# A change to a kernel

A Trainium2 kernel in raw Bass. Each change is traced through the code before it is run; then its result is given, and at the end why.

## The inputs

From the reference program:

~~~python
D_MODEL = 1024
BATCH = 1
SEQ = 256
DEPTH = 1
N_MEM = 256
SSD_EXPAND = 2
D_INNER = SSD_EXPAND * D_MODEL
SSD_HEAD_DIM = 64
SSD_HEADS = D_INNER // SSD_HEAD_DIM
SSD_GROUPS = 4
SSD_STATE = 128
CONV_WIDTH = 4
SSD_CHUNK = 128
XBC_DIM = D_INNER + 2 * SSD_GROUPS * SSD_STATE
MLA_HEADS = 16
QK_NOPE_DIM = 64
QK_ROPE_DIM = 32
QK_HEAD_DIM = QK_NOPE_DIM + QK_ROPE_DIM
V_HEAD_DIM = 64
Q_LORA_RANK = 384
KV_LORA_RANK = 256
ROPE_THETA = 10000.0
Q_BLOCK = 128
XA_HEADS = 4
XA_HEAD_DIM = D_MODEL // XA_HEADS
N_EXPERT_GROUPS = 4
EXPERTS_PER_GROUP = 8
N_EXPERTS = N_EXPERT_GROUPS * EXPERTS_PER_GROUP
TOP_K = 2
D_EXPERT = 256
RMS_EPS = 1e-6
IN_SPLITS = (D_INNER, XBC_DIM, SSD_HEADS, Q_LORA_RANK, KV_LORA_RANK, QK_ROPE_DIM, D_MODEL, D_MODEL)
IN_PROJ_DIM = D_INNER + XBC_DIM + SSD_HEADS + Q_LORA_RANK + KV_LORA_RANK + QK_ROPE_DIM + 2 * D_MODEL
PLE_DIM = 256
MIX_WIDTH = D_MODEL
HG_WIDTH = D_MODEL // 2
HG_HEADS = 4
HG_DK = HG_WIDTH // HG_HEADS
HG_CHUNK = 64
def setup_inputs(seed=0):
    out = dict(first_inputs(seed))
    for name, value in second_inputs(seed + 1).items():
        if name != "x":
            out[name + "_2"] = value
    return out
def setup_inputs(seed=0):
    import zlib
    import numpy as np
    out = dict(_drawn_inputs(seed))
    spreads = {}
    factors = {'ssd_norm': 3.183,
     'q_a_norm': 8.0,
     'kv_a_norm': 4.364,
     'norm_xattn': 5.792,
     'norm_mem': 3.575,
     'b_router_group': 22.523,
     'b_router_expert': 25.839,
     'hg_out_norm_2': 2.814,
     'norm_moe': 6.75,
     'sb_out_norm_2': 2.807}
    for name, (base, spread) in spreads.items():
        noise = np.random.default_rng([zlib.crc32(name.encode()), seed]).standard_normal(out[name].shape)
        drawn = base * np.exp(spread * noise) if base else spread * noise
        out[name] = jnp.asarray(drawn.astype(out[name].dtype))
    for name, factor in factors.items():
        out[name] = (out[name] * factor).astype(out[name].dtype)
    return out
~~~

## The kernel

This version passes the check below. Parts that the changes do not touch are left out, as marked.

~~~python
import numpy as np
import concourse.bass as bass
from concourse import mybir
F32 = mybir.dt.float32
F32R = mybir.dt.float32r
I32 = mybir.dt.int32
U8 = mybir.dt.uint8
ALU = mybir.AluOpType
ACT = mybir.ActivationFunctionType
AX = mybir.AxisListType
KB = 1024
NEG = -1.0e30
EPS = 1e-6
NRAW = 4
NSPL = 3
PIECE = 2048
CAP = 64
def flat(x):
    if x is None:
        return []
    if isinstance(x, list):
        return [t for y in x for t in flat(y)]
    return [x]
class Prog:
    ENGINES = ("pe", "act", "dve", "pool", "sp")
    def __init__(self, part):
        self.part = part
        self.q = {e: [] for e in self.ENGINES}
        self.held = {e: [] for e in self.ENGINES}
        self.count = {}
    def put(self, e, fn, after, chain=True):
        waits = flat(after) + self.held[e]
        self.held[e] = []
        if chain and e in ("act", "dve", "pool") and self.q[e]:
            waits.append((e, len(self.q[e]) - 1, self.part))
        self.q[e].append((fn, waits, None))
        return e, len(self.q[e]) - 1, self.part
    def dma(self, out, in_, sem, after=None, eng="sp"):
        waits = flat(after) + self.held[eng]
        self.held[eng] = []
        self.count[sem] = self.count.get(sem, 0) + 16
        self.q[eng].append((lambda e: e.dma_start(out, in_), waits, sem))
        return "dma", sem, self.count[sem]
    def last(self):
        return [(e, len(self.q[e]) - 1, self.part) for e in ("pe", "act", "dve", "pool") if self.q[e]]
    def barrier(self):
        for e in ("pe", "act", "dve", "pool"):
            self.held[e] += [t for t in self.last() if t[0] != e]
    def act(self, out, in_, func, after=None, chain=True, **kw):
        return self.put("act", lambda e: e.activation(out, in_, func, **kw), after, chain)
    def tt(self, out, a, b, op, after=None, chain=True):
        return self.put("dve", lambda e: e.tensor_tensor(out, a, b, op), after, chain)
    def ts(self, out, a, s1, s2, op0, op1=None, after=None):
        if op1 is None:
            return self.put("dve", lambda e: e.tensor_scalar(out, a, s1, None, op0), after)
        return self.put("dve", lambda e: e.tensor_scalar(out, a, s1, s2, op0, op1), after)
    def stt(self, out, a, s, b, op0, op1, after=None):
        return self.put("dve", lambda e: e.scalar_tensor_tensor(out=out, in0=a, scalar=s, in1=b, op0=op0, op1=op1), after)
    def red(self, out, a, op, after=None):
        return self.put("dve", lambda e: e.tensor_reduce(out, a, AX.X, op), after)
    def copy(self, out, a, after=None):
        return self.put("dve", lambda e: e.tensor_copy(out, a), after)
    def mm(self, out, lhsT, rhs, start=True, stop=True, after=None, loose=False):
        return self.put("pe", lambda e: e.matmul(out, lhsT, rhs, start=start, stop=stop, skip_group_check=loose), after)
    def tr(self, out, in_, ident, after=None):
        return self.put("pe", lambda e: e.transpose(out, in_, ident), after)
    def emit(self, nc, sems):
# ... lines 68 to 115 left out
    def __init__(self, P, raw, hi, lo, seq):
        self.P, self.raw, self.hi, self.lo, self.seq = P, raw, hi, lo, seq
        self.rec = []
        self.nload = self.nsplit = self.i = 0
        self.limit = len(seq) if seq is not None else 0
        self.split_tok, self.load_tok, self.free_tok = {}, {}, {}
    def _load(self, j):
        views, n = self.seq[j][:2]
        s = j % NRAW
        tok = None
        for off, a, b, v in views:
            dst = self.raw[s][:, off:off + a * b].rearrange("p (a b) -> p a b", a=a) if len(views) == 1 else None
            if dst is None:
                tot = sum(x[2] for x in views)
                dst = self.raw[s][:, 0:a * tot].rearrange("p (a b) -> p a b", a=a)[:, :, off:off + b]
            tok = self.P.dma(dst, v, f"w{s}", after=self.split_tok.get(j - NRAW))
        self.load_tok[j] = tok
    def _split(self, j):
        n, maps = self.seq[j][1:]
        s, d = j % NRAW, j % NSPL
        raw, hi, lo = self.raw[s], self.hi[d], self.lo[d]
        for dst, src in maps or [(lambda x: x[:, 0:n], lambda x: x[:, 0:n])]:
            t = self.P.act(dst(hi), src(raw), ACT.Copy, after=[self.load_tok[j], self.free_tok.get(j - NSPL)], chain=False)
            self.split_tok[j] = self.P.tt(dst(lo), src(raw), dst(hi).bitcast(F32), ALU.subtract,
                                          after=[t, self.load_tok[j], self.free_tok.get(j - NSPL)], chain=False)
    def ahead(self):
        while self.nsplit < self.limit and self.nsplit <= self.i + 2 and \
                (self.nsplit < NSPL or self.nsplit - NSPL in self.free_tok):
            while self.nload < len(self.seq) and self.nload <= self.nsplit:
                self._load(self.nload)
                self.nload += 1
            self._split(self.nsplit)
            self.nsplit += 1
        while self.nload < len(self.seq) and self.nload - NRAW < self.nsplit:
            self._load(self.nload)
            self.nload += 1
    def next(self, views, maps=None, out=None):
        kt, cols = views[0][1], sum(v[2] for v in views)
        n = kt * cols
        assert n <= PIECE
        self.rec.append((views, n, maps))
        if self.seq is None:
            i = self.i
            self.i += 1
            self.free_tok[i] = None
            d = 0
            tok = None
        else:
            i = self.i
            self.ahead()
            self.i += 1
            d = i % NSPL
            tok = self.split_tok[i]
        n = out or n
        assert n <= PIECE
        h = self.hi[d][:, 0:n].rearrange("p (a b) -> p a b", a=kt)
        l = self.lo[d][:, 0:n].rearrange("p (a b) -> p a b", a=kt)
        return h, l, tok, i
    def free(self, i, tok):
        self.free_tok[i] = tok
    def state(self):
        return self.nload, self.nsplit, self.i, dict(self.load_tok)
    def enter(self, P, state, limit):
        self.P, self.limit = P, limit
        self.nload, self.nsplit, self.i, load = state
        self.load_tok = dict(load)
        self.split_tok = {j: None for j in range(self.nsplit)}
        self.free_tok = {j: None for j in range(self.i)}
class Banks:
    def __init__(self, P, banks):
        self.P, self.banks, self.i = P, banks, 0
        self.tok = [None] * len(banks)
    def get(self, among=None):
        among = among or range(len(self.banks))
        among = list(among)
        b = among[self.i % len(among)]
        self.i += 1
        t, self.tok[b] = self.tok[b], None
        return b, self.banks[b], t
    def free(self, b, tok):
        self.tok[b] = flat(tok)
NCONST = 8
def constants():
    p = np.arange(128)
    ident = np.eye(128, dtype=np.float32)
# ... lines 201 to 216 left out
    for i in range(7):
        L = 2 << i
        same = (p[:, None] // L) == (p[None, :] // L)
        masks[:, i, :] = same & ((p[:, None] % L) < L // 2) & ((p[None, :] % L) >= L // 2)
    reset = np.tile((np.arange(1024) % 64 != 0).astype(np.float32)[None, :], (128, 1))
    slots = np.concatenate([np.tile(np.arange(256, dtype=np.float32)[None, :], (128, 1)),
                            (128 * np.arange(16)[None, :] + p[:, None]).astype(np.float32)], axis=1)
    return {"c_slots": slots, "c_mat": cst, "c_masks": masks.reshape(128, 7 * 128), "c_reset": reset}
def program(nc, I, out, parts, mem, seq, bounds, taps=None):
    P = parts["start"]
    W = Weights(P, mem["raw"], mem["hi"], mem["lo"], seq)
    W.limit = bounds[0]
    B = Banks(P, mem["ps"])
    ends = []
    def enter(name, state, limit, count):
        nonlocal P
        P = parts[name]
        P.count = dict(count)
        W.enter(P, state, limit)
        B.P = P
        B.tok = [None] * len(B.banks)
    def tap(name, ap, after):
        if taps is not None:
            t = P.dma(taps[name], ap, "taps", after=after)
            for e in ("pe", "act", "dve"):
                P.held[e].append(t)
    def kp(v, kt):
        return v.rearrange("(k p) n -> p k n", p=128)
    XUh, XUl, H, T8, T8b = mem["XUh"], mem["XUl"], mem["H"], mem["T8"], mem["T8b"]
    cst, ones = mem["cst"], mem["ones"]
    ident = cst[:, 0:128]
# ... lines 248 to 252 left out
    R = mem["R"]
# ... lines 254 to 298 left out
    for j in range(2):
        t_dsk = P.copy(dsk[64 * j:64 * j + 64, :],
                       d32[64 * j:64 * j + 64, :].rearrange("p (i two) -> p two i", two=2)[:, j, :], after=[t_c])
    def split(h, l, src, after):
        t = P.act(h, src, ACT.Copy, after=after)
        return P.tt(l, src, h.bitcast(F32), ALU.subtract, after=[t] + flat(after))
    def rstd(src, nt, D, after):
        sq = T8[:, 0:nt, :]
        t = P.act(sq, src[:, 0:nt, :], ACT.Square, after=after)
        b, ps, tf = B.get()
        for k in range(nt):
            tm = P.mm(ps[:, 0:256], ones[:, :], sq[:, k, :], k == 0, k == nt - 1, after=[t, tf, t_ones])
        r = mem["rs"]
        t = P.act(r[:, 0, :], ps[:, 0:256], ACT.Ln, after=[tm, t_eps], scale=1.0 / D, bias=epsc)
        B.free(b, t)
        t = P.act(r[:, 1, :], r[:, 0, :], ACT.Exp, scale=-0.5)
        return r[:, 1, :], t
    def norm(src, nt, D, gain, dst, after):
        r, t = rstd(src, nt, D, after)
        for k in range(nt):
            t2 = P.stt(dst[:, k, :], src[:, k, :], gain[:, k:k + 1], r, ALU.mult, ALU.mult, after=[t, after])
        return t2
    def norm_split(src, nt, D, gain, h, l, after):
        t = norm(src, nt, D, gain, T8b, after)
        return split(h, l, T8b[:, 0:nt, :], [t])
    def triple(ps, h, l, xh, xl, kt, first, last, after, k0=0, loose=False, hl=None):
        for k in range(kt):
            st, sp = first and k == 0, last and k == kt - 1
            P.mm(ps, h(k), xh(k), st, False, after=after, loose=loose)
            P.mm(ps, h(k), xl(k), False, False, loose=loose)
            t = P.mm(ps, l(k), xh(k), False, sp, loose=loose)
        return t
    def linear(w, c0, ncol, xh, xl, kt, ready, evac, k_cols=256):
        for c in range(c0, c0 + ncol, k_cols):
            h, l, tw, i = W.next([(0, kt, k_cols, kp(w, kt)[:, :, c:c + k_cols])])
            b, ps, tf = B.get()
            nt = k_cols // 128
            for j in range(nt):
                t = triple(ps[:, 256 * j:256 * j + 256], lambda k: h[:, k, 128 * j:128 * j + 128],
                           lambda k: l[:, k, 128 * j:128 * j + 128], lambda k: xh[:, k, :], lambda k: xl[:, k, :],
                           kt, True, True, [tw, tf, ready])
            W.free(i, t)
            B.free(b, evac((c - c0) // 128, nt, ps[:, 0:256 * nt].rearrange("p (t n) -> p t n", t=nt), t))
    def linear_tok(w, c0, ncol, xh, xl, kt, ready, evac):
        for c in range(c0, c0 + ncol, 256):
            h, l, tw, i = W.next([(0, kt, 256, kp(w, kt)[:, :, c:c + 256])])
            b, ps, tf = B.get()
            for j in range(2):
                t = triple(ps[:, 256 * j:256 * j + 256], lambda k: xh[:, k, 128 * j:128 * j + 128],
                           lambda k: xl[:, k, 128 * j:128 * j + 128], lambda k: h[:, k, :], lambda k: l[:, k, :],
                           kt, True, True, [tw, tf, ready])
            W.free(i, t)
            B.free(b, evac(c - c0, ps[:, :].rearrange("p (t n) -> p t n", t=2), t))
    def transposes(dst, srcs, after):
        toks = []
        for g in range(0, len(srcs), 4):
            b, ps, tf = B.get()
            n = min(4, len(srcs) - g)
            for j in range(n):
                t = P.tr(ps[:, 128 * j:128 * j + 128], srcs[g + j], ident, after=[after, tf, t_c])
            t = P.copy(dst(g, n), ps[:, 0:128 * n].rearrange("p (a n) -> p a n", a=n), after=[t])
            B.free(b, t)
            toks.append(t)
        return toks[-1]
    b, ps, tf = B.get()
# ... lines 364 to 369 left out
        b, ps, tf = B.get()
# ... lines 371 to 382 left out
    TWO = 2.0 * np.pi
# ... lines 384 to 387 left out
    MAGIC = 12582912.0
# ... lines 389 to 400 left out
    xh, xl = XUh, XUl
# ... lines 402 to 407 left out
    h, l, tw, i = W.next([(0, 8, 32, kp(w_in, 8)[:, :, 5120:5152])], rep4, 1024)
    b, ps, tf = B.get()
# ... lines 410 to 424 left out
    b, ps, tf = B.get()
# ... lines 426 to 434 left out
    def ev_lora(f, n, ps, t, base):
        for j in range(n):
            d, k = dest[base + j]
            t = P.copy(d[:, k, :], ps[:, j, :], after=[t])
        return t
    linear(w_in, 5152, 512, xh, xl, 8, t_u, lambda f, n, ps, t: ev_lora(f, n, ps, t, f))
    b, ps, tf = B.get()
    for j, (c, n, m) in enumerate(((5664, 128, None), (5792, 32, rep4))):
        h, l, tw, i = W.next([(0, 8, n, kp(w_in, 8)[:, :, c:c + n])], m, 1024)
# ... lines 444 to 451 left out
    BT, CT = R("BT", [128, 4, 256], F32, 0), R("CT", [128, 4, 256], F32, 4 * KB)
# ... lines 453 to 485 left out
    b, ps, tf = B.get()
# ... lines 487 to 500 left out
    M = R("M", [128, 2, 8, 128], F32, 64 * KB)
    CE = R("CE", [128, 8, 128], F32, 72 * KB)
# ... lines 503 to 525 left out
        b, ps, tf = B.get()
# ... lines 527 to 538 left out
        b, ps, tf = B.get()
# ... lines 540 to 557 left out
    def ev_z(f, n, ps, t):
        s = (f // 2) % 2
        t = P.act(sz[:, 2 * s:2 * s + n, :], ps, ACT.Silu, after=[t, zt[s]])
        zt[s] = P.tt(xs[:, f:f + n, :], xs[:, f:f + n, :], sz[:, 2 * s:2 * s + n, :], ALU.mult, after=[t])
        return t
# ... lines 563 to 570 left out
    G = R("G", [128, 8, 256], F32, 0)
    t_g = [None]
    def ev_gate(f, n, ps, t):
        t_g[0] = P.act(G[:, f:f + n, :], ps, ACT.Sigmoid, after=[t])
        return t_g[0]
    linear(w_in, 5824, 1024, xh, xl, 8, t_u, ev_gate)
    def ev_ssd(f, n, ps, t):
        t_g[0] = P.tt(G[:, f:f + n, :], G[:, f:f + n, :], ps, ALU.mult, after=[t, t_g0])
        return t_g[0]
# ... lines 580 to 599 left out
        h, l, tw, i = W.next([(0, 3, 384, kp(wq, 3)[:, :, 384 * q:384 * q + 384])], qmap)
        h, l = (x.rearrange("p a b -> p (a b)") for x in (h, l))
        b, ps, tf = B.get()
# ... lines 603 to 605 left out
        t2 = P.act(qn[:, 2 * q:2 * q + 2, :], ps[:, :].rearrange("p (a n) -> p a n", a=2), ACT.Copy, after=[t])
        B.free(b, t2)
        b, ps, tf = B.get()
# ... lines 609 to 616 left out
        h, l, tw, i = W.next([(0, 2, 1024, kp(wkv, 2)[:, :, 1024 * q:1024 * q + 1024])], kvmap)
# ... lines 618 to 638 left out
        b, ps, tf = B.get()
# ... lines 640 to 655 left out
    SC = 96.0 ** -0.5
# ... lines 657 to 671 left out
        ta = P.stt(Pm0[:, :, :], p0[:, :].rearrange("p (a n) -> p a n", a=4), SC, nqk4, ALU.mult, ALU.add, after=[t0, t_ptr])
# ... lines 673 to 700 left out
        b, ps, tf = B.get()
# ... lines 702 to 712 left out
    def ev_gate2(f, n, ps, t):
        t_g[0] = P.act(G2[:, f:f + n, :], ps, ACT.Sigmoid, after=[t])
        return t_g[0]
# ... lines 716 to 718 left out
    def ev_mla(f, n, ps, t):
        t = P.tt(G2[:, f:f + n, :], G2[:, f:f + n, :], ps, ALU.mult, after=[t, t_g0])
        P.tt(G[:, f:f + n, :], G[:, f:f + n, :], G2[:, f:f + n, :], ALU.add, after=[t_gs])
        t_g[0] = t_mx[0] = split(MXh[:, f:f + n, :], MXl[:, f:f + n, :], G[:, f:f + n, :], P.last())
        return t
    t_mx = [None]
    linear(I["w_mla_out"][0], 0, 1024, OAh, OAl, 8, t_oa, ev_mla)
    def ev_res(f, n, ps, t):
        t_g[0] = P.tt(H[:, f:f + n, :], H[:, f:f + n, :], ps, ALU.add, after=[t])
        return t_g[0]
# ... lines 729 to 735 left out
        b, ps, tf = B.get()
# ... lines 737 to 747 left out
    def ev_to(dst):
        def ev(f, n, ps, t):
            t_g[0] = P.act(dst[:, f:f + n, :], ps, ACT.Copy, after=[t])
            return t_g[0]
        return ev
    def ev_tok(dst):
        def ev(c, ps, t):
            t_g[0] = P.act(dst[:, :, c:c + 256], ps, ACT.Copy, after=[t])
            return t_g[0]
        return ev
# ... lines 758 to 762 left out
    PXT = [R(f"PXT{j}", [128, 4, 256], F32, (24 + 4 * j) * KB) for j in range(2)]
# ... lines 764 to 781 left out
    for mj in range(2):
        for r in range(2):
            b, ps, tf = B.get()
            for a in range(2):
                for j in range(2):
                    t = P.tr(ps[:, 256 * a + 128 * j:256 * a + 128 * j + 128], Px[j][:, 2 * r + a, 128 * mj:128 * mj + 128], ident, after=[toks, tf])
            t_px = P.act(PXT[mj][:, 2 * r:2 * r + 2, :], ps[:, :].rearrange("p (a n) -> p a n", a=2), ACT.Copy, after=[t])
            B.free(b, t_px)
    for hd in range(4):
        b, ps, tf = B.get()
        for e in range(2):
            for mj in range(2):
                t = P.mm(ps[:, 256 * e:256 * e + 256], v2[:, mj, 256 * hd + 128 * e:256 * hd + 128 * e + 128],
                         PXT[mj][:, hd, :], mj == 0, mj == 1, after=[t_px, tf])
        t_ox = split(OXh[:, 2 * hd:2 * hd + 2, :], OXl[:, 2 * hd:2 * hd + 2, :], ps[:, :].rearrange("p (a n) -> p a n", a=2), [t])
        B.free(b, t_ox)
    linear(I["w_xo"][0], 0, 1024, OXh, OXl, 8, t_ox, ev_res)
    t_h = t_g[0]
    tap("h2", H[:, :, :], t_h)
    P.barrier()
    t_xt = norm_split(H, 8, 1024, col["norm_moe"], XUh[:, :, :], XUl[:, :, :], [t_h])
    CBt = R("CBt", [128, 32, 256], F32, 0)
    lg = R("lg", [128, 2, 40], F32, 32 * KB)
    rt = R("rt", [128, 256], F32, 33 * KB)
    comb = R("comb", [128, 2, 128], F32, 34 * KB)
    combT = R("combT", [128, 256], F32, 35 * KB)
    h, l, tw, i = W.next([(0, 8, 4, kp(I["w_router_group"][0], 8)), (4, 8, 32, kp(I["w_router_expert"][0], 8))])
    b, ps, tf = B.get()
    for j in range(2):
        t = triple(ps[:, 64 * j:64 * j + 36], lambda k: XUh[:, k, 128 * j:128 * j + 128], lambda k: XUl[:, k, 128 * j:128 * j + 128],
                   lambda k: h[:, k, :], lambda k: l[:, k, :], 8, True, True, [tw, tf, t_xt])
    W.free(i, t)
    t = P.tt(lg[:, :, 0:36], ps[:, 0:128].rearrange("p (a n) -> p a n", a=2)[:, :, 0:36],
             brt[:, 0:36].unsqueeze(1).broadcast_to([128, 2, 36]), ALU.add, after=[t, t_c])
    B.free(b, t)
    tap("lg", lg[:, :, 0:36], t)
    def first_of(dst, v, mx, n, s):
        P.ts(dst, v, mx, None, ALU.is_equal)
        P.ts(s, dst, -1000.0, 1000.0, ALU.mult, ALU.add)
        P.tt(s, s, iota[:, 0:n], ALU.add)
        P.red(rt[:, 255:256], s, ALU.min)
        return P.ts(dst, iota[:, 0:n], rt[:, 255:256], None, ALU.is_equal)
    slots = R("slots", [128, 272], F32, 38 * KB)
    flag = mem["flag"]
# ... lines 826 to 830 left out
    t_slots = P.dma(slots[:, :], I["c_slots"], "slots", after=P.last())
    P.put("dve", lambda e: e.memset(comb[:, :, :], 0.0), None)
    P.tt(strict[:, :], ones[:, :], tri, ALU.subtract)
    for j in range(2):
        gl, el = lg[:, j, 0:4], lg[:, j, 4:36]
        gm, ng, gs, gw = (rt[:, i:i + 1] for i in range(0, 4))
        og, s4, e4 = rt[:, 8:12], rt[:, 12:16], rt[:, 16:20]
        ein, o1, o2, s8, ea = rt[:, 24:32], rt[:, 32:40], rt[:, 40:48], rt[:, 48:56], rt[:, 56:64]
        m1, m2, dl, w2, w1, dn = (rt[:, i:i + 1] for i in range(64, 70))
        big = rt[:, 96:128].rearrange("p (g e) -> p g e", g=4)
        P.red(gm, gl, ALU.max)
        t = P.ts(ng, gm, -1.0, None, ALU.mult)
# ... lines 843 to 857 left out
        P.ts(dn, w2, 1.0, None, ALU.add, after=[t])
# ... lines 859 to 861 left out
        for k, o in enumerate((o1, o2)):
            P.tt(ohs[:, j, k, :].rearrange("p (g e) -> p g e", g=4), o.unsqueeze(1).broadcast_to([128, 4, 8]),
                 og.unsqueeze(2).broadcast_to([128, 4, 8]), ALU.mult)
        P.ts(comb[:, j, 0:32], ohs[:, j, 0, :], w1, None, ALU.mult)
        P.stt(comb[:, j, 0:32], ohs[:, j, 1, :], w2, comb[:, j, 0:32], ALU.mult, ALU.add)
        t = P.tt(sel[:, j, :], ohs[:, j, 0, :], ohs[:, j, 1, :], ALU.add)
    b, ps, tf = B.get()
# ... lines 869 to 872 left out
    t = P.mm(ps[:, 128:160], ones[:, :], sel[:, 1, :], False, True)
    P.red(rt[:, 70:71], ps[:, 128:160], ALU.max, after=[t])
    P.copy(flag[:, 0:1], rt[:, 70:71])
    for j in range(2):
        t = P.stt(rk[:, j, 0:32], iota, 64.0, ps[:, 64 * j:64 * j + 32], ALU.mult, ALU.add)
        for k in range(2):
            P.tt(rk[:, j, 32:64], ohs[:, j, k, :], rk[:, j, 0:32], ALU.mult)
            t = P.red(comb[:, j, 32 + k:33 + k], rk[:, j, 32:64], ALU.add)
    B.free(b, t)
    b, ps, tf = B.get()
    for j in range(2):
        t2 = P.tr(ps[:, 128 * j:128 * j + 128], comb[:, j, :], ident, after=[t, tf])
    t = P.copy(combT[:, :], ps[:, 0:256], after=[t2])
    B.free(b, t)
    tap("combT", combT[0:32, :], t)
    b, ps, tf = B.get()
    for k in range(2):
        t2 = P.mm(ps[:, 256 * k:256 * k + 256], ident[0:64, 32 + k:33 + k].broadcast_to([64, 128]), combT[0:64, :], after=[t, tf])
    t = P.copy(posrow[:, :, :], ps[:, :].rearrange("p (a n) -> p a n", a=2), after=[t2])
    B.free(b, t)
    def gated(pfx, steps, xh, xl, ready):
        hs = [R(f"{pfx}hs{j}", [128, 2, 256], F32, (40 + 2 * j) * KB) for j in range(2)]
        ah = [R(f"{pfx}ah{j}", [128, 2, 256], F32R, (44 + 2 * j) * KB) for j in range(2)]
        al = [R(f"{pfx}al{j}", [128, 2, 256], F32R, (48 + 2 * j) * KB) for j in range(2)]
        ybanks = [B.banks[4 + j] for j in range(4)]
        yfree = flat([B.tok[4 + j] for j in range(4)])
        n = len(steps)
        used = [None, None]
        def up(e):
            g, u, _, scale, ts = steps[e]
            res = []
            for w in (g, u):
                h, l, tw, i = W.next([(0, 8, 256, kp(w, 8))])
                b, ps, tf = B.get(range(4))
                for j in range(2):
                    t = triple(ps[:, 256 * j:256 * j + 256], lambda k: h[:, k, 128 * j:128 * j + 128],
                               lambda k: l[:, k, 128 * j:128 * j + 128], lambda k: xh[:, k, :], lambda k: xl[:, k, :],
                               8, True, True, [tw, tf, ready])
                W.free(i, t)
                res.append((b, ps[:, :].rearrange("p (a n) -> p a n", a=2), t))
            s = e % 2
            (bg, pg, tg), (bu, pu, tu) = res
            t = P.act(hs[s][:, :, :], pg, ACT.Silu, after=[tg, used[s]])
            B.free(bg, t)
            t = P.tt(hs[s][:, :, :], hs[s][:, :, :], pu, ALU.mult, after=[t, tu])
            B.free(bu, t)
            if scale is not None:
                t = P.tt(hs[s][:, :, :], hs[s][:, :, :], scale.unsqueeze(1).broadcast_to([128, 2, 256]), ALU.mult, after=[ts])
            return split(ah[s][:, :, :], al[s][:, :, :], hs[s][:, :, :], [t, used[s]])
        def down(e, ta):
            h, l, tw, i = W.next([(0, 2, 1024, kp(steps[e][2], 2))])
            s = e % 2
            for d in range(8):
                ps = ybanks[d // 2][:, 256 * (d % 2):256 * (d % 2) + 256]
                for k in range(2):
                    st, sp = e == 0 and k == 0 and d % 2 == 0, e == n - 1 and k == 1
                    c = slice(128 * d, 128 * d + 128)
                    P.mm(ps, h[:, k, c], ah[s][:, k, :], st, False, after=[tw, ta, yfree], loose=True)
                    P.mm(ps, h[:, k, c], al[s][:, k, :], False, False, loose=True)
                    t = P.mm(ps, l[:, k, c], ah[s][:, k, :], False, sp, loose=True)
            W.free(i, t)
            used[s] = t
            return t
        ta = up(0)
        for e in range(n):
            tb = up(e + 1) if e + 1 < n else None
            t = down(e, ta)
            ta = tb
        return [y[:, :].rearrange("p (a n) -> p a n", a=2) for y in ybanks], t
    wg, wu, wd = I["w_exp_gate"][0], I["w_exp_up"][0], I["w_exp_down"][0]
    def add_y(ys, t):
        for j in range(4):
            P.tt(H[:, 2 * j:2 * j + 2, :], H[:, 2 * j:2 * j + 2, :], ys[j], ALU.add, after=[t])
    def dense():
        for q in range(16):
            b, ps, tf = B.get()
            for j in range(2):
                e = 2 * q + j
                t2 = P.mm(ps[:, 256 * j:256 * j + 256], ident[0:32, e:e + 1].broadcast_to([32, 128]), combT[0:32, :], after=[t, tf])
            t_cb = P.act(CBt[:, 2 * q:2 * q + 2, :], ps[:, :].rearrange("p (a n) -> p a n", a=2), ACT.Copy, after=[t2])
            B.free(b, t_cb)
        add_y(*gated("moe", [(wg[e], wu[e], wd[e], CBt[:, e, :], t_cb) for e in range(32)], XUh, XUl, None))
    def sparse():
        XTh, XTl = R("XTh", [128, 2, 1024], F32R, 0), R("XTl", [128, 2, 1024], F32R, 8 * KB)
        Pg = [R(f"Pg{i}", [128, 2, 256], F32R, (16 + 2 * i) * KB) for i in range(2)]
        PT = [R(f"PT_{i}", [128, 256], F32R, (20 + i) * KB) for i in range(2)]
        ah = [R(f"spah{i}", [128, 2, 128], F32R, (22 + i) * KB) for i in range(4)]
        al = [R(f"spal{i}", [128, 2, 128], F32R, (26 + i) * KB) for i in range(4)]
        hs = [R(f"sphs{i}", [128, 2, 64], F32, 30 * KB + 512 * i) for i in range(2)]
        pg = R("pgrp", [128, 8, 2, 2], F32, 31 * KB)
        wsl = R("wsl", [128, 16], F32, 31 * KB + 512)
        eq = [R(f"speq{i}", [128, 256], F32, (32 + i) * KB) for i in range(2)]
        Xgh = [R(f"Xgh{i}", [128, 8, 256], F32R, (40 + 16 * i) * KB) for i in range(2)]
        Xgl = [R(f"Xgl{i}", [128, 8, 256], F32R, (48 + 16 * i) * KB) for i in range(2)]
        Yh = [XUh[:, 4 * i:4 * i + 4, :].rearrange("p a n -> p (a n)") for i in range(2)]
        Yl = [XUl[:, 4 * i:4 * i + 4, :].rearrange("p a n -> p (a n)") for i in range(2)]
        iota256, sid = slots[:, 0:256], slots[:, 256:272]
        ybanks = [B.banks[4 + j] for j in range(4)]
        dbanks = [B.banks[2], B.banks[3]]
        for i in range(4):
            o = 64 * (1 - i % 2)
            for x in (ah[i], al[i]):
                t_z = P.ts(x[:, :, o:o + 64], ones[:, 0:128].rearrange("p (a n) -> p a n", a=2), 0.0, None, ALU.mult,
                           after=[t_slots])
        for g in range(8):
            t_pg = P.ts(pg[:, g, :, :], comb[:, :, 32:34], -256.0 * g, None, ALU.add)
        for j in range(2):
            for q in range(2):
                b, ps, tf = B.get(range(4))
                for r in range(4):
                    t = P.tr(ps[:, 128 * r:128 * r + 128], T8b[:, 4 * q + r, 128 * j:128 * j + 128], ident, after=[tf])
                c = slice(512 * q, 512 * q + 512)
                t_xt = split(XTh[:, j, c], XTl[:, j, c], ps[:, :], [t])
                B.free(b, t_xt)
        used = [None] * 4
        ready = {}
        def gather(g):
            s = g % 2
            for j in range(2):
                P.ts(eq[j][:, :], iota256, pg[:, g, j, 0:1], None, ALU.is_equal)
                t = P.stt(Pg[s][:, j, :], iota256, pg[:, g, j, 1:2], eq[j][:, :], ALU.is_equal, ALU.add, after=used)
            b, ps, tf = B.get(range(2))
            for r in range(2):
                for j in range(2):
                    t2 = P.mm(ps[:, 2 * r:2 * r + 2], Pg[s][:, j, 128 * r:128 * r + 128].bitcast(F32),
                              comb[:, j, 4 * g + 2 * r:4 * g + 2 * r + 2], j == 0, j == 1, after=[t, tf])
            for r in range(2):
                for o in range(2):
                    p = slice(64 * o, 64 * o + 64)
                    t3 = P.act(wsl[p, 2 * g + r:2 * g + r + 1], ps[p, 2 * r + o:2 * r + o + 1], ACT.Copy, after=[t2])
            B.free(b, t3)
            toks = [t3]
            for x, X, eng in ((XTh, Xgh, "act"), (XTl, Xgl, "dve")):
                for q in range(4):
                    b, ps, tf = B.get(range(2))
                    for r in range(2):
                        for j in range(2):
                            k = 2 * q + r
                            t2 = P.mm(ps[:, 256 * r:256 * r + 256], x[:, j, 128 * k:128 * k + 128], Pg[s][:, j, :],
                                      j == 0, j == 1, after=[t, tf, t_xt])
                    v = ps[:, :].rearrange("p (a n) -> p a n", a=2)
                    if eng == "act":
                        t3 = P.act(X[s][:, 2 * q:2 * q + 2, :], v, ACT.Copy, after=[t2])
                    else:
                        t3 = P.copy(X[s][:, 2 * q:2 * q + 2, :], v, after=[t2])
                    B.free(b, t3)
                toks.append(t3)
            ready[g] = toks
        def up(e):
            g, s = e // 4, (e // 4) % 2
            c = slice(64 * (e % 4), 64 * (e % 4) + 64)
            b, ps, tf = B.get(range(2))
            for n, w in enumerate((wg[e], wu[e])):
                h, l, tw, i = W.next([(0, 8, 256, kp(w, 8))])
                for j in range(2):
                    m = 2 * n + j
                    t = triple(ps[:, 64 * m:64 * m + 64], lambda k: h[:, k, 128 * j:128 * j + 128],
                               lambda k: l[:, k, 128 * j:128 * j + 128], lambda k: Xgh[s][:, k, c], lambda k: Xgl[s][:, k, c],
                               8, True, True, [tw, tf, ready[g]])
                W.free(i, t)
            v = ps[:, 0:256].rearrange("p (a n) -> p a n", a=4)
            x, u = hs[e % 2], e % 4
            o = slice(64 * (e % 2), 64 * (e % 2) + 64)
            t = P.act(x[:, :, :], v[:, 0:2, :], ACT.Silu, after=[t])
            t = P.tt(x[:, :, :], x[:, :, :], v[:, 2:4, :], ALU.mult, after=[t])
            B.free(b, t)
            return split(ah[u][:, :, o], al[u][:, :, o], x[:, :, :], [t, used[u]])
        def down(e, ta):
            h, l, tw, i = W.next([(0, 2, 1024, kp(wd[e], 2))])
            u, odd = e % 4, e % 2 == 1
            for f in range(2):
                c = slice(512 * f, 512 * f + 512)
                for k in range(2):
                    P.mm(dbanks[f][:, :], ah[u][:, k, :], h[:, k, c], not odd and k == 0, False,
                         after=[tw, ta, t_z, None if odd else B.tok[2:4]])
                    P.mm(dbanks[f][:, :], al[u][:, k, :], h[:, k, c], False, False)
                    t = P.mm(dbanks[f][:, :], ah[u][:, k, :], l[:, k, c], False, odd and k == 1)
            W.free(i, t)
            used[u] = t
            return t
        back = [None, None]
        def leave(p, t):
            s, w = p % 2, wsl[:, p:p + 1]
            P.ts(eq[0][:, :], posrow[:, 0, :], sid[:, p:p + 1], None, ALU.is_equal)
            P.stt(PT[s][:, :], posrow[:, 1, :], sid[:, p:p + 1], eq[0][:, :], ALU.is_equal, ALU.add, after=[back[s]])
            for f in range(2):
                c = slice(512 * f, 512 * f + 512)
                ta = P.act(Yh[s][:, c], dbanks[f][:, :], ACT.Copy, after=[t, back[s]], scale=w)
                td = P.stt(Yl[s][:, c], dbanks[f][:, :], w, Yh[s][:, c].bitcast(F32), ALU.mult, ALU.subtract, after=[ta])
                B.tok[2 + f] = [td]
            return td
        def scatter(p, t):
            s = p % 2
            for d in range(8):
                ps = ybanks[d // 2][:, 256 * (d % 2):256 * (d % 2) + 256]
                c = slice(128 * d, 128 * d + 128)
                P.mm(ps, Yh[s][:, c], PT[s][:, :], p == 0 and d % 2 == 0, False, after=[t], loose=True)
                t2 = P.mm(ps, Yl[s][:, c], PT[s][:, :], False, p == 15, loose=True)
            back[s] = t2
            return t2
        gather(0)
        ta, late = up(0), None
        for e in range(32):
            if e % 4 == 1 and e < 28:
                gather(e // 4 + 1)
            tb = up(e + 1) if e < 31 else None
            if late:
                scatter(*late)
                late = None
            t = down(e, ta)
            ta = tb
            if e % 2 == 1:
                late = (e // 2, leave(e // 2, t))
        t = scatter(*late)
        add_y([y[:, :].rearrange("p (a n) -> p a n", a=2) for y in ybanks], t)
    state, count = W.state(), P.count
    ends.append(W.i)
    enter("sparse", state, bounds[1], count)
    sparse()
    after_sparse, n_sparse = W.state(), dict(P.count)
    if seq is None:
        W.rec = W.rec[:state[2]]
    enter("dense", state, bounds[1], count)
    dense()
    ends.append(W.i)
    assert W.state()[:3] == after_sparse[:3] and P.count == n_sparse
    enter("end", W.state(), bounds[2], P.count)
    t_h = None
# ... lines 1101 to 1104 left out
    t_reset = P.dma(reset[:, :], I["c_reset"], "reset", after=P.last())
    t_u2 = norm_split(H, 8, 1024, col["attn_pre_norm_2"], XUh[:, :, :], XUl[:, :, :], [t_h])
    w2 = I["w_in_2"][0]
    hq, hz = R("hq", [128, 4, 256], F32, 0), R("hz", [128, 4, 256], F32, 4 * KB)
# ... lines 1109 to 1111 left out
    def ev_f(dst, func):
        def ev(f, n, ps, t):
            t_g[0] = P.act(dst[:, f:f + n, :], ps, func, after=[t])
            return t_g[0]
        return ev
    linear(w2, 0, 512, XUh, XUl, 8, t_u2, ev_f(hq, ACT.Silu))
    linear(w2, 1536, 512, XUh, XUl, 8, t_u2, ev_f(hg, ACT.Silu))
    linear(w2, 512, 512, XUh, XUl, 8, t_u2, ev_f(hz, ACT.Copy))
    linear_tok(w2, 1024, 512, XUh, XUl, 8, t_u2, ev_tok(hv_))
# ... lines 1121 to 1144 left out
    P.stt(a(e2), a(hz), 0.0, a(e1), ALU.min, ALU.subtract, after=[t])
# ... lines 1146 to 1153 left out
    P.tt(a(e3), a(e3), a(e2), ALU.add, after=[t])
# ... lines 1155 to 1163 left out
        b, ps, tf = B.get()
# ... lines 1165 to 1169 left out
    for lv in range(8):
        L = 2 << lv
        m = L // 2
        X = Xs[lv % 2]
# ... lines 1174 to 1219 left out
        b, ps, tf = B.get()
# ... lines 1221 to 1233 left out
    Z = R("Z", [128, 4, 384], F32, 36 * KB)
# ... lines 1235 to 1237 left out
    for g in range(2):
# ... lines 1239 to 1252 left out
        for hl in range(4):
# ... lines 1254 to 1256 left out
            t = P.mm(ps[:, 256:384], tri, Sp[:, hl, 256:384])
            t = P.tt(Z[:, hl, :], Z[:, hl, :], ps[:, 0:384], ALU.subtract, after=[t])
            B.free(b, t)
        t = P.act(a(Z), a(Z), ACT.Exp, after=[t])
        b, ps, tf = B.get()
# ... lines 1262 to 1273 left out
    def post(src, gain, after):
        t = norm(src, 8, 1024, gain, T8b, after)
        return P.tt(H[:, :, :], H[:, :, :], T8b[:, :, :], ALU.add)
    t_h = post(mx, col["attn_post_norm_2"], [t_g[0]])
    tap("h4", H[:, :, :], t_h)
    P.barrier()
    t_u3 = norm_split(H, 8, 1024, col["ffn_pre_norm_2"], XUh[:, :, :], XUl[:, :, :], [t_h])
    pin = R("pin", [128, 2, 256], F32, 0)
    pT = R("pT", [128, 2, 256], F32, 2 * KB)
    PTh, PTl = R("PTh", [128, 2, 256], F32R, 4 * KB), R("PTl", [128, 2, 256], F32R, 6 * KB)
    wgu, wdn = I["w_gate_up_2"][0], I["w_down_2"][0]
    ys, t = gated("ffn", [(wgu[:, 256 * c:256 * c + 256], wgu[:, 2816 + 256 * c:2816 + 256 * c + 256],
                           wdn[256 * c:256 * c + 256, :], None, None) for c in range(11)], XUh, XUl, t_u3)
    ff = R("ff", [128, 8, 256], F32, 52 * KB)
    for j in range(4):
        t2 = P.copy(ff[:, 2 * j:2 * j + 2, :], ys[j], after=[t])
        B.free(4 + j, t2)
    t_h = post(ff, col["ffn_post_norm_2"], [t2])
    tap("h5", H[:, :, :], t_h)
    t_p = P.dma(pin[:, :, :], I["p_2"][0, 0].rearrange("(t p) d -> p t d", p=128), "p", after=[t_u3])
    b, ps, tf = B.get()
    for j in range(4):
        t = P.tr(ps[:, 128 * j:128 * j + 128], pin[:, j % 2, 128 * (j // 2):128 * (j // 2) + 128], ident, after=[t_p, tf])
    t = P.copy(pT[:, :, :], ps[:, :].rearrange("p (a n) -> p a n", a=2), after=[t])
    B.free(b, t)
    t_pt = split(PTh[:, :, :], PTl[:, :, :], pT[:, :, :], [t])
    t_hx = split(XUh[:, :, :], XUl[:, :, :], H[:, :, :], [t_h] + P.last())
    pg = R("pg", [128, 8, 256], F32, 60 * KB)
    linear(I["ple_gate_2"][0], 0, 1024, XUh, XUl, 8, t_hx, ev_f(pg, ACT.Sigmoid))
    t_pg = t_g[0]
    def ev_ple(f, n, ps, t):
        t = P.tt(pg[:, f:f + n, :], pg[:, f:f + n, :], ps, ALU.mult, after=[t, t_pg])
        t_g[0] = P.tt(H[:, f:f + n, :], H[:, f:f + n, :], pg[:, f:f + n, :], ALU.add, after=[t_h])
        return t
    linear(I["ple_proj_2"][0], 0, 1024, PTh, PTl, 2, t_pt, ev_ple, k_cols=256)
    t_h = t_g[0]
    ot = R("ot", [128, 2, 1024], F32, 68 * KB)
    for j in range(2):
        for q in range(2):
            b, ps, tf = B.get()
            for r in range(4):
                t = P.tr(ps[:, 128 * r:128 * r + 128], H[:, 4 * q + r, 128 * j:128 * j + 128], ident, after=[t_h, tf])
            t = P.copy(ot[:, j, 512 * q:512 * q + 512], ps[:, :], after=[t])
            B.free(b, t)
        P.dma(out[0, 128 * j:128 * j + 128, :], ot[:, j, :], "out", after=[t])
    return W.rec, ends + [W.i]
def build(nc, I, out, taps=None):
    base = (nc.sbuf_base + 63) // 64 * 64
    at = [base]
    used = set()
    def sb(name, shape, dt, offset=None):
        n = 1
        for s in shape[1:]:
            n *= s
        n *= 1 if dt == U8 else 4
        if offset is None:
            offset = at[0]
            at[0] += (n + 63) // 64 * 64
        return nc.alloc_sbuf_tensor_at(name, shape, dt, offset=offset)
# ... lines 1333 to 1336 left out
    mem["XUh"], mem["XUl"] = sb("XUh", [128, 8, 256], F32R), sb("XUl", [128, 8, 256], F32R)
# ... lines 1338 to 1355 left out
    def R(name, shape, dt, offset):
        if name not in made:
            n = 4
            for s in shape[1:]:
                n *= s
            assert offset + n <= size, (name, offset + n, size)
            made[name] = sb(name, shape, dt, rbase + offset)
        return made[name]
    mem["R"] = R
    mem["posi"] = R("posi", [128, 256], I32, 18 * KB)
    mem["ps"] = [nc.alloc_psum_tensor(f"ps{i}", [128, 512], F32) for i in range(8)]
# ... lines 1367 to 1371 left out
    sems = {n: nc.alloc_semaphore(f"s_{n}") for n in [e + n for n in names for e in Prog.ENGINES[:4]] + sorted(total)}
    runs = {n: p.emit(nc, sems) for n, p in parts.items()}
    flag = mem["flag"]
    def run(name, e):
        runs["start"](name, e)
        most = e.value_load(flag[0:1, 0:1])
        with e.If(most > CAP):
            runs["dense"](name, e)
        with e.If(most <= CAP):
            runs["sparse"](name, e)
        runs["end"](name, e)
    with nc.Block() as block:
        @block.tensor
        def _(e):
            run("pe", e)
        @block.scalar
        def _(e):
            run("act", e)
        @block.vector
        def _(e):
            run("dve", e)
        @block.gpsimd
        def _(e):
            run("pool", e)
        @block.sync
        def _(e):
            run("sp", e)
            for n in ("out", "taps"):
                if n in total:
                    e.wait_ge(sems[n], total[n])
def kernel(**inputs):
    import concourse.bacc as bacc
    from concourse.bass_utils import run_bass_kernel_spmd
    nc = bacc.Bacc("TRN2", target_bir_lowering=False, num_devices=1)
    arrays = {f"in_{k}": np.ascontiguousarray(v) for k, v in inputs.items()}
    arrays.update({f"in_{k}": v for k, v in constants().items()})
    aps = {k[3:]: nc.dram_tensor(k, a.shape, mybir.dt.from_np(a.dtype), kind="ExternalInput").ap() for k, a in arrays.items()}
    out = nc.dram_tensor("out_0", (1, 256, 1024), F32, kind="ExternalOutput").ap()
    build(nc, aps, out)
    r = run_bass_kernel_spmd(nc, [arrays], core_ids=[0])
    return r.results[0]["out_0"]
~~~

## The check

Each version is built for the chip and then run in the instruction-level simulator with its race detector on. The run must end, and the outputs must be finite and agree with the reference within bounds. A version can fail by a data race, a semaphore race, a deadlock, NaN or inf, wrong values, a read of memory that it has not written, or a refusal by the build. The simulator fills memory that was never written with NaN and refuses most reads of bytes that still belong to an earlier tile. The race detector takes semaphore waits and drains, with what follows from them, as order. Queue order serves between TensorE's matmuls and transposes, except in the row-tile case below; on another engine it does not order a compute instruction's write after an earlier compute instruction's read, whatever the distance. It also counts as data races, when nothing orders them, two engines on one PSUM bank and 32-partition quadrant, reads included; two matmuls from different row tiles of one tiling mode into one bank and quadrant; and two Pool instructions in which different Q7 cores both read or both write the same 16 partitions, the cores being counted from each operand's start partition. A wait on an engine's compute instruction covers its earlier compute instructions. Most reads of SBUF or PSUM bytes last written under another tensor's name are refused, padding included.

## Change 1, to the kernel above

~~~diff
--- before.py
+++ after.py
@@ -802,9 +802,9 @@
     t_xt = norm_split(H, 8, 1024, col["norm_moe"], XUh[:, :, :], XUl[:, :, :], [t_h])
     CBt = R("CBt", [128, 32, 256], F32, 0)
     lg = R("lg", [128, 2, 40], F32, 32 * KB)
-    rt = R("rt", [128, 256], F32, 33 * KB)
-    comb = R("comb", [128, 2, 128], F32, 34 * KB)
-    combT = R("combT", [128, 256], F32, 35 * KB)
+    rt = R("rt", [128, 256], F32, 31 * KB)
+    comb = R("comb", [128, 2, 128], F32, 33 * KB)
+    combT = R("combT", [128, 256], F32, 34 * KB)
     h, l, tw, i = W.next([(0, 8, 4, kp(I["w_router_group"][0], 8)), (4, 8, 32, kp(I["w_router_expert"][0], 8))])
     b, ps, tf = B.get()
     for j in range(2):
@@ -890,14 +890,15 @@
         t2 = P.mm(ps[:, 256 * k:256 * k + 256], ident[0:64, 32 + k:33 + k].broadcast_to([64, 128]), combT[0:64, :], after=[t, tf])
     t = P.copy(posrow[:, :, :], ps[:, :].rearrange("p (a n) -> p a n", a=2), after=[t2])
     B.free(b, t)
-    def gated(pfx, steps, xh, xl, ready):
-        hs = [R(f"{pfx}hs{j}", [128, 2, 256], F32, (40 + 2 * j) * KB) for j in range(2)]
-        ah = [R(f"{pfx}ah{j}", [128, 2, 256], F32R, (44 + 2 * j) * KB) for j in range(2)]
-        al = [R(f"{pfx}al{j}", [128, 2, 256], F32R, (48 + 2 * j) * KB) for j in range(2)]
+    def gated(pfx, steps, xh, xl, ready, group):
+        nb = 2 * group
+        hs = [R(f"{pfx}hs{j}", [128, 2, 256], F32, (40 + 2 * j) * KB) for j in range(nb)]
+        ah = [R(f"{pfx}ah{j}", [128, 2, 256], F32R, (40 + 2 * (nb + j)) * KB) for j in range(nb)]
+        al = [R(f"{pfx}al{j}", [128, 2, 256], F32R, (40 + 2 * (2 * nb + j)) * KB) for j in range(nb)]
         ybanks = [B.banks[4 + j] for j in range(4)]
         yfree = flat([B.tok[4 + j] for j in range(4)])
         n = len(steps)
-        used = [None, None]
+        used = [None] * nb
         def up(e):
             g, u, _, scale, ts = steps[e]
             res = []
@@ -910,7 +911,7 @@
                                8, True, True, [tw, tf, ready])
                 W.free(i, t)
                 res.append((b, ps[:, :].rearrange("p (a n) -> p a n", a=2), t))
-            s = e % 2
+            s = e % nb
             (bg, pg, tg), (bu, pu, tu) = res
             t = P.act(hs[s][:, :, :], pg, ACT.Silu, after=[tg, used[s]])
             B.free(bg, t)
@@ -921,7 +922,7 @@
             return split(ah[s][:, :, :], al[s][:, :, :], hs[s][:, :, :], [t, used[s]])
         def down(e, ta):
             h, l, tw, i = W.next([(0, 2, 1024, kp(steps[e][2], 2))])
-            s = e % 2
+            s = e % nb
             for d in range(8):
                 ps = ybanks[d // 2][:, 256 * (d % 2):256 * (d % 2) + 256]
                 for k in range(2):
@@ -933,11 +934,12 @@
             W.free(i, t)
             used[s] = t
             return t
-        ta = up(0)
-        for e in range(n):
-            tb = up(e + 1) if e + 1 < n else None
-            t = down(e, ta)
-            ta = tb
+        ta = {e: up(e) for e in range(group)}
+        for e0 in range(0, n, group):
+            for e in range(e0 + group, min(e0 + 2 * group, n)):
+                ta[e] = up(e)
+            for e in range(e0, min(e0 + group, n)):
+                t = down(e, ta[e])
         return [y[:, :].rearrange("p (a n) -> p a n", a=2) for y in ybanks], t
     wg, wu, wd = I["w_exp_gate"][0], I["w_exp_up"][0], I["w_exp_down"][0]
     def add_y(ys, t):
@@ -951,17 +953,17 @@
                 t2 = P.mm(ps[:, 256 * j:256 * j + 256], ident[0:32, e:e + 1].broadcast_to([32, 128]), combT[0:32, :], after=[t, tf])
             t_cb = P.act(CBt[:, 2 * q:2 * q + 2, :], ps[:, :].rearrange("p (a n) -> p a n", a=2), ACT.Copy, after=[t2])
             B.free(b, t_cb)
-        add_y(*gated("moe", [(wg[e], wu[e], wd[e], CBt[:, e, :], t_cb) for e in range(32)], XUh, XUl, None))
+        add_y(*gated("moe", [(wg[e], wu[e], wd[e], CBt[:, e, :], t_cb) for e in range(32)], XUh, XUl, None, 2))
     def sparse():
         XTh, XTl = R("XTh", [128, 2, 1024], F32R, 0), R("XTl", [128, 2, 1024], F32R, 8 * KB)
         Pg = [R(f"Pg{i}", [128, 2, 256], F32R, (16 + 2 * i) * KB) for i in range(2)]
         PT = [R(f"PT_{i}", [128, 256], F32R, (20 + i) * KB) for i in range(2)]
         ah = [R(f"spah{i}", [128, 2, 128], F32R, (22 + i) * KB) for i in range(4)]
         al = [R(f"spal{i}", [128, 2, 128], F32R, (26 + i) * KB) for i in range(4)]
-        hs = [R(f"sphs{i}", [128, 2, 64], F32, 30 * KB + 512 * i) for i in range(2)]
-        pg = R("pgrp", [128, 8, 2, 2], F32, 31 * KB)
-        wsl = R("wsl", [128, 16], F32, 31 * KB + 512)
-        eq = [R(f"speq{i}", [128, 256], F32, (32 + i) * KB) for i in range(2)]
+        hs = [R(f"sphs{i}", [128, 256], F32, (34 + i) * KB) for i in range(2)]
+        pg = R("pgrp", [128, 8, 2, 2], F32, 30 * KB)
+        wsl = R("wsl", [128, 16], F32, 30 * KB + 512)
+        eq = [R(f"speq{i}", [128, 256], F32, (31 + i) * KB) for i in range(2)]
         Xgh = [R(f"Xgh{i}", [128, 8, 256], F32R, (40 + 16 * i) * KB) for i in range(2)]
         Xgl = [R(f"Xgl{i}", [128, 8, 256], F32R, (48 + 16 * i) * KB) for i in range(2)]
         Yh = [XUh[:, 4 * i:4 * i + 4, :].rearrange("p a n -> p (a n)") for i in range(2)]
@@ -1019,24 +1021,34 @@
                 toks.append(t3)
             ready[g] = toks
         def up(e):
-            g, s = e // 4, (e // 4) % 2
-            c = slice(64 * (e % 4), 64 * (e % 4) + 64)
+            g, s, p = e // 4, (e // 4) % 2, e // 2
+            c = slice(128 * (p % 2), 128 * (p % 2) + 128)
             b, ps, tf = B.get(range(2))
             for n, w in enumerate((wg[e], wu[e])):
                 h, l, tw, i = W.next([(0, 8, 256, kp(w, 8))])
-                for j in range(2):
-                    m = 2 * n + j
-                    t = triple(ps[:, 64 * m:64 * m + 64], lambda k: h[:, k, 128 * j:128 * j + 128],
-                               lambda k: l[:, k, 128 * j:128 * j + 128], lambda k: Xgh[s][:, k, c], lambda k: Xgl[s][:, k, c],
-                               8, True, True, [tw, tf, ready[g]])
+                t = triple(ps[:, 256 * n:256 * n + 256], lambda k: Xgh[s][:, k, c], lambda k: Xgl[s][:, k, c],
+                           lambda k: h[:, k, :], lambda k: l[:, k, :], 8, True, True, [tw, tf, ready[g]])
                 W.free(i, t)
-            v = ps[:, 0:256].rearrange("p (a n) -> p a n", a=4)
-            x, u = hs[e % 2], e % 4
-            o = slice(64 * (e % 2), 64 * (e % 2) + 64)
-            t = P.act(x[:, :, :], v[:, 0:2, :], ACT.Silu, after=[t])
-            t = P.tt(x[:, :, :], x[:, :, :], v[:, 2:4, :], ALU.mult, after=[t])
+            r = slice(64 * (e % 2), 64 * (e % 2) + 64)
+            x = hs[p % 2]
+            t = P.act(x[r, :], ps[r, 0:256], ACT.Silu, after=[t, turned[p % 2]])
+            t = P.stt(x[r, :], x[r, :], wsl[r, p:p + 1], ps[r, 256:512], ALU.mult, ALU.mult, after=[t, ready[g]])
             B.free(b, t)
-            return split(ah[u][:, :, o], al[u][:, :, o], x[:, :, :], [t, used[u]])
+            return t
+        turned = [None, None]
+        def turn(p, t):
+            b, ps, tf = B.get(range(2))
+            for k in range(2):
+                t2 = P.tr(ps[:, 128 * k:128 * k + 128], hs[p % 2][:, 128 * k:128 * k + 128], ident, after=[t, tf])
+            turned[p % 2] = t2
+            v = ps[:, 0:256].rearrange("p (a n) -> p a n", a=2)
+            own = [((2 * p + o) % 4, slice(64 * o, 64 * o + 64)) for o in range(2)]
+            for u, c in own:
+                t3 = P.act(ah[u][:, :, c], v[:, :, c], ACT.Copy, after=[t2, used[u]])
+            for u, c in own:
+                t3 = P.tt(al[u][:, :, c], v[:, :, c], ah[u][:, :, c].bitcast(F32), ALU.subtract, after=[t3, used[u]])
+            B.free(b, t3)
+            return t3
         def down(e, ta):
             h, l, tw, i = W.next([(0, 2, 1024, kp(wd[e], 2))])
             u, odd = e % 4, e % 2 == 1
@@ -1052,13 +1064,12 @@
             return t
         back = [None, None]
         def leave(p, t):
-            s, w = p % 2, wsl[:, p:p + 1]
+            s = p % 2
             P.ts(eq[0][:, :], posrow[:, 0, :], sid[:, p:p + 1], None, ALU.is_equal)
             P.stt(PT[s][:, :], posrow[:, 1, :], sid[:, p:p + 1], eq[0][:, :], ALU.is_equal, ALU.add, after=[back[s]])
             for f in range(2):
                 c = slice(512 * f, 512 * f + 512)
-                ta = P.act(Yh[s][:, c], dbanks[f][:, :], ACT.Copy, after=[t, back[s]], scale=w)
-                td = P.stt(Yl[s][:, c], dbanks[f][:, :], w, Yh[s][:, c].bitcast(F32), ALU.mult, ALU.subtract, after=[ta])
+                td = split(Yh[s][:, c], Yl[s][:, c], dbanks[f][:, :], [t, back[s]])
                 B.tok[2 + f] = [td]
             return td
         def scatter(p, t):
@@ -1071,18 +1082,20 @@
             back[s] = t2
             return t2
         gather(0)
-        ta, late = up(0), None
-        for e in range(32):
-            if e % 4 == 1 and e < 28:
-                gather(e // 4 + 1)
-            tb = up(e + 1) if e < 31 else None
+        up(0)
+        tu, late = up(1), None
+        for p in range(16):
+            if p < 15:
+                up(2 * p + 2)
+            ta = turn(p, tu)
+            if p < 15:
+                tu = up(2 * p + 3)
+            if p % 2 == 0 and p < 14:
+                gather(p // 2 + 1)
             if late:
                 scatter(*late)
-                late = None
-            t = down(e, ta)
-            ta = tb
-            if e % 2 == 1:
-                late = (e // 2, leave(e // 2, t))
+            down(2 * p, ta)
+            late = (p, leave(p, down(2 * p + 1, ta)))
         t = scatter(*late)
         add_y([y[:, :].rearrange("p (a n) -> p a n", a=2) for y in ybanks], t)
     state, count = W.state(), P.count
@@ -1283,7 +1296,7 @@
     PTh, PTl = R("PTh", [128, 2, 256], F32R, 4 * KB), R("PTl", [128, 2, 256], F32R, 6 * KB)
     wgu, wdn = I["w_gate_up_2"][0], I["w_down_2"][0]
     ys, t = gated("ffn", [(wgu[:, 256 * c:256 * c + 256], wgu[:, 2816 + 256 * c:2816 + 256 * c + 256],
-                           wdn[256 * c:256 * c + 256, :], None, None) for c in range(11)], XUh, XUl, t_u3)
+                           wdn[256 * c:256 * c + 256, :], None, None) for c in range(11)], XUh, XUl, t_u3, 1)
     ff = R("ff", [128, 8, 256], F32, 52 * KB)
     for j in range(4):
         t2 = P.copy(ff[:, 2 * j:2 * j + 2, :], ys[j], after=[t])
~~~

### Trace

**Step 1. The hunks in order.**
- Tensor offsets: `rt` moves 33→31 KB, `comb` 34→33, `combT` 35→34. `lg` stays at 32 KB.
- `gated` takes `group`. `nb = 2*group` slots for `hs`, `ah`, `al`, with offsets derived from `nb`; `used` has `nb` entries; `s = e % nb`.
- `gated`'s driver loop emits `up` in groups, then `down` in groups. The moe call passes 2, the ffn call 1.
- `sparse` layout: `sphs` becomes [128,256] at 34 and 35 KB, `pgrp` at 30 KB, `wsl` at 30 KB+512, `speq` at 31 and 32 KB.
- `sparse.up` swaps operands, so output rows are slots, and applies `wsl`. A new `turn` transposes and splits.
- `leave` loses its scale and uses `split`. The sparse driver runs per pair.

**Step 2. Do the moved start-part tensors collide?** `rt` is 1024 B at 31..32 KB, `lg` 320 B from 32 KB, `comb` 1 KB at 33..34, `combT` 34..35. These are disjoint. `CBt` is 32·256·4 = 32 KB, so its slot 31 now shares bytes with `rt`. Each `CBt[:, e, :]` is written under its own name before its read. The offsets of `posrow`, `ohs`, `rk`, `sel` and `strict` are in lines left out. `posrow` cannot lie in old `combT` (35..36), since both had to survive into `dense`, nor in old `comb` (34..35), live in `sparse`. Whether an unseen scratch tensor lies in 31..32 KB cannot be settled from the printed lines.

**Step 3. Sparse layout.** `spal3` ends at 30 KB. `pgrp` takes 128 B from 30 KB, `wsl` 64 B from 30 KB+512, `speq` 31..33, `comb` 33..34 (still read by `gather`), `sphs` 34..36. `speq` covers `rt` and `lg`; the DVE waited for the ACT work on them while building the routing. `sphs0` covers `combT`: is its last PE read ordered before the ACT write? The Silu waits on the PE `triple`, later in PE order than the `posrow` matmuls, and a wait covers earlier instructions. Nothing in `sparse` reads `combT`. That closes.

**Step 4. `gated`.** Group 1 gives `nb=2`: hs 40,42; ah 44,46; al 48,50, the old addresses. With n=11: up0; e0=0 emits up1, down0; e0=10 emits no up, then down10. Old order exactly. Group 2 gives hs 40..48, ah 48..56, al 56..64 KB, below the 76 KB that `ot` uses. The newly used bytes were last touched before the `P.barrier()` ahead of `norm_split`. Trips: up0, up1; e0=0: up2, up3, down0, down1; e0=2: up4 (slot 0, `used[0]` from down0), up5, down2, down3; e0=30: down30, down31. Each slot's `used` is set before reuse. `hs[s]` is rewritten after `used[s]`, whose PE matmul waited on the DVE half of the split, so both readers of `hs` are done.

**Step 5. Do both branches consume weights in one order?** The record kept is dense's, because `W.rec = W.rec[:state[2]]`. Sparse: up0, up1; p=0: up2, up3, down0, down1; p=1: up4, up5, down2, down3; p=14: up30, up31, down28, down29; p=15: down30, down31. This equals step 4's order. Each `up` still calls next, free, next, free, and `down` next then free, so `ahead()` makes the same decisions and the `assert` on state and count holds.

**Step 6. `up`'s arithmetic.** For e=5: g=1, p=2, c = 0:128, r = 64:128; its old columns were 64*(5%4) = 64:128, the same slots. For e=31: g=7, p=15, c = 128:256, r = 64:128. Output `ps[:, 256*n:...]` is 128 slots × 256, half a bank; the second group's start clears bits only after the first group closed. The three terms are XhWh, XhWl, XlWh. `wsl[r, p]`: `gather` writes column `2*g + r` with half `o`, and p = 2g + p%2, so it matches. `wsl` is written by ACT, and the DVE waits on `ready[g]`, which holds that token. The `stt` has one PSUM tensor input, and `x` and the pointer scalar start on the same partition, so the Trainium skill's warnings on PSUM inputs and start quadrants (VectorE and PSUM pages) are respected.

**Step 7. `hs` lifetimes.** At p=0, up(2) writes `hs[1]` with `turned[1]` None, a first use. At p=1, up(4) writes `hs[0]` waiting on `turned[0]` from turn(0). turn(p) waits on `tu`, the DVE token of up(2p+1), which covers up(2p). Both halves of `hs[p%2]` are written by then, so the 128-row transpose reads no unwritten byte.

**Step 8. `turn`.** Transposed block k has hidden 128k+partition by slot, matching `kp(wd[e], 2)` in `down`. `own` gives u=(2p+o)%4 and columns 64o; the zeros were set at 64*(1-i%2), the other half. ACT copies twice, the DVE then waits on the second ACT token, so the two do not share the bank at once; the bank is freed by the last DVE token. `used[u]` comes from pair p-2. `down` waits on `ta`, that last DVE token, covering ACT by transitivity.

**Step 9. Banks 0 and 1.** Could an unfreed bank be taken again? `up`, `turn` and each piece of `gather` free before the next `get`. In `up` the DVE reads after ACT's Silu, so its token covers both readers.

**Step 10. `gather` timing.** It is called at p=0,2,..,12 for g=1..7, before up(4g) at p=2g-1. Writing `Xgh[g%2]` waits on this gather's matmuls, later on PE than the ups of group g-2 (the last emitted are those of g-1). For `Pg[s]`, `after=used` names downs later than gather(g-2); gather(1) is a first use. Covered.

**Step 11. `leave` and `scatter`.** The removed scale is now in `up`, and the down projection is linear, so values agree. `split` keeps the wait on `[t, back[s]]`; DVE reads `dbanks` after ACT. `B.tok[2+f]` is set before down(2p+2) consumes it. `late` is replaced every trip, so scatter runs for 0..14 in the loop and 15 after it, starting at p==0 and stopping at p==15.

**Step 12. Deadlock.** Every token waited on was put earlier, and queues run in order, so no cycle forms.

**Step 13. Weighing.** No fault was found. The riskiest new access is the full-width transpose of `hs[p%2]` with its reuse, closed by `after=[t, tf]` and `turned[p % 2]`. The remaining doubt is the unseen scratch offsets near 31 KB. The forecast is a pass.

Verdict before the run: it passes the check (chance of passing: 88 in 100).

### Result

The version passed the check.

## Why change 1 passed

A near version failed with a data race:

~~~text
PsumBankConflict: PSUM bank conflict (core 0): DVE READ(ps0) and the earlier Activation READ(ps0) both use PSUM bank 0, partitions 0-31, and nothing orders them: the earlier instruction is Activation instruction #344 and engine DVE is only synchronized with Activation instructions through #343.
Prior Instruction I-15982 : ACT Activation wait:S[s_actsparse]>=24 out=[dt.float32r@spah1_148_set+64:[[256, 128], [128, 2], [1, 64]]] in=[dt.float32@ps0_set+64:[[512, 128], [128, 2], [1, 64]], 0, 1, 0] func=ActivationFunctionType.Copy  update:S[s_actsparse]++1
[cut]
~~~

From that version to this one:

~~~diff
--- before.py
+++ after.py
@@ -1043,7 +1043,9 @@
             turned[p % 2] = t2
             v = ps[:, 0:256].rearrange("p (a n) -> p a n", a=2)
-            for o in range(2):
-                u, c = (2 * p + o) % 4, slice(64 * o, 64 * o + 64)
-                t3 = split(ah[u][:, :, c], al[u][:, :, c], v[:, :, c], [t2, used[u]])
+            own = [((2 * p + o) % 4, slice(64 * o, 64 * o + 64)) for o in range(2)]
+            for u, c in own:
+                t3 = P.act(ah[u][:, :, c], v[:, :, c], ACT.Copy, after=[t2, used[u]])
+            for u, c in own:
+                t3 = P.tt(al[u][:, :, c], v[:, :, c], ah[u][:, :, c].bitcast(F32), ALU.subtract, after=[t3, used[u]])
             B.free(b, t3)
             return t3
~~~

The place most easily broken is `turn`, where ACT and DVE both read one PSUM bank. In the near version each trip of `for o in range(2)` called `split`, so the order was ACT copy (o=0), DVE subtract (o=0), ACT copy (o=1), DVE subtract (o=1). Of the two copies, the first subtract waited only on the first, and the second copy waited on `[t2, used[u]]` and on ACT's own chain, never on that subtract. ACT and DVE could then read the bank together. The message shows this: the ACT instruction writes `spah1_148_set+64` from `ps0_set+64`, the o=1 copy, while DVE is synchronized with ACT only through #343, one short of #344. The DVE instruction itself is cut; it is likely the o=0 subtract.

This version issues both copies first. `t3` leaves the first loop as the second copy's token, and each subtract has `after=[t3, used[u]]`, so no DVE read starts before both ACT reads end. `B.free(b, t3)` then passes on the last subtract.

The rule is in the message and in the Trainium skill's PSUM page: two engines on one bank and quadrant collide, reads included, even on disjoint columns. That page measured ScalarE-read with VectorE-read, so on a chip the near version's two reads, if they met in time, could raise the collision error and return wrong data; this kernel on a chip: not run.

The trace in hindsight. The forecast was right. Step 8 decided it: both ACT copies come first and the DVE waits on the second token. One reason in step 2 is false: `posrow` does not have to survive into `dense`, which does not read it. It cannot lie in old `combT` because it is written before the branch and `dense` reads `combT` after that, so the conclusion stands. Recounted: `CBt` is 32·256·4 = 32 KB, so slot 31 shares 31..32 KB with `rt`; the group-2 buffers of `gated` run from 40 to 64 KB; both branches fetch weights as up0 to up3, down0, down1, and so on to down30, down31; `gather` runs at the even p from 0 to 12 for g=1 to 7. Step 2 left open whether unseen scratch lies at 31..32 KB; the simulator's pass settles that no forbidden overlap was met there in the branches run, and no more. Step 4 took the last use of 52..64 KB before the barrier partly from left-out lines.

To carry over. When ACT and DVE both read one PSUM bank and quadrant in several pieces, check that the first DVE read waits for the last ACT read, or that each later ACT read waits for the DVE reads before it; a wait only for the copy of its own piece is not enough.
